# A change to a kernel

A Trainium2 kernel in raw Bass. Each change is traced through the code before it is run; then its result is given, and at the end why.

## The inputs

From the reference program:

~~~python
D_MODEL = 1024
BATCH = 1
SEQ = 512
DEPTH = 1
DEC_BATCH = 1
DEC_SEQ = 64
PAST_LEN = 128
CHUNK = 64
D_MIX = D_MODEL
POOL_WIDTH = D_MIX // 2
POOL_WINDOWS = (2, 4, 8, 16)
POOL_GROUPS = len(POOL_WINDOWS)
POOL_GROUP = POOL_WIDTH // POOL_GROUPS
POOL_HIST = max(POOL_WINDOWS) - 1
GLA_HEADS = 4
GLA_DV = (D_MIX - POOL_WIDTH) // GLA_HEADS
GLA_DK = GLA_DV // 2
GATE_RANK = 16
GATE_NORMALIZER = 16.0
N_IN = POOL_WIDTH + 2 * GLA_HEADS * GLA_DK + 2 * GLA_HEADS * GLA_DV + GATE_RANK
SPLITS = (POOL_WIDTH,
          POOL_WIDTH + GLA_HEADS * GLA_DK,
          POOL_WIDTH + 2 * GLA_HEADS * GLA_DK,
          POOL_WIDTH + 2 * GLA_HEADS * GLA_DK + GLA_HEADS * GLA_DV,
          POOL_WIDTH + 2 * GLA_HEADS * GLA_DK + 2 * GLA_HEADS * GLA_DV)
NUM_EXPERTS = 32
TOP_K = 4
EXPERT_FF = D_MODEL
SWIGLU_LIMIT = 7.0
SWIGLU_ALPHA = 1.702
MOE_BLOCK = 128
LN_EPS = 1e-5
RMS_EPS = 1e-6
kernel_name = "hybrid_pool_gla_moe_stream_step"
_drawn_inputs = setup_inputs
def setup_inputs(seed: int = 0) -> dict:
    key = jax.random.key(seed)
    ks = jax.random.split(key, 24)
    beta = (8.0 * DEPTH) ** -0.25
    nrm = lambda kk, shape, s: jax.random.normal(kk, shape, jnp.float32) * s
    return {
        "x_prompt": nrm(ks[0], (BATCH, SEQ, D_MODEL), 1.0),
        "x_sample": nrm(ks[1], (DEC_BATCH, DEC_SEQ, D_MODEL), 1.0),
        "state_pool": nrm(ks[2], (DEPTH, DEC_BATCH, POOL_HIST, POOL_WIDTH), 1.0),
        "state_gla": nrm(ks[3], (DEPTH, DEC_BATCH, GLA_HEADS, GLA_DK, GLA_DV), 1.0),
        "w_in": nrm(ks[4], (DEPTH, D_MODEL, N_IN), D_MODEL ** -0.5),
        "w_pool": nrm(ks[5], (DEPTH, POOL_GROUPS, POOL_GROUP, POOL_GROUP), POOL_GROUP ** -0.5),
        "pool_scale": 1.0 + nrm(ks[6], (DEPTH, POOL_WIDTH), 0.02),
        "w_gate_up": nrm(ks[7], (DEPTH, GATE_RANK, GLA_HEADS * GLA_DK), GATE_RANK ** -0.5),
        "b_gate": nrm(ks[8], (DEPTH, GLA_HEADS * GLA_DK), 0.01),
        "gla_norm_w": 1.0 + nrm(ks[9], (DEPTH, GLA_DV), 0.02),
        "w_out": nrm(ks[10], (DEPTH, D_MIX, D_MODEL), beta * D_MIX ** -0.5),
        "ln1_g": 1.0 + nrm(ks[11], (DEPTH, D_MODEL), 0.02),
        "ln1_b": nrm(ks[12], (DEPTH, D_MODEL), 0.01),
        "w_router": nrm(ks[13], (DEPTH, D_MODEL, NUM_EXPERTS), D_MODEL ** -0.5),
        "b_router": nrm(ks[14], (DEPTH, NUM_EXPERTS), 0.01),
        "w_gu": nrm(ks[15], (DEPTH, NUM_EXPERTS, D_MODEL, 2 * EXPERT_FF), D_MODEL ** -0.5),
        "b_gu": nrm(ks[16], (DEPTH, NUM_EXPERTS, 2 * EXPERT_FF), 0.01),
        "w_down": nrm(ks[17], (DEPTH, NUM_EXPERTS, EXPERT_FF, D_MODEL), beta * EXPERT_FF ** -0.5),
        "b_down": nrm(ks[18], (DEPTH, NUM_EXPERTS, D_MODEL), 0.01),
        "ln2_g": 1.0 + nrm(ks[19], (DEPTH, D_MODEL), 0.02),
        "ln2_b": nrm(ks[20], (DEPTH, D_MODEL), 0.01),
    }
def setup_inputs(seed=0):
    import zlib
    import numpy as np
    out = dict(_drawn_inputs(seed))
    spreads = {}
    factors = {'pool_scale': 2.768,
     'b_gate': 7.911,
     'b_router': 2.938,
     'b_gu': 8.0,
     'b_down': 8.0,
     'ln2_g': 2.834,
     'ln2_b': 5.898}
    for name, (base, spread) in spreads.items():
        noise = np.random.default_rng([zlib.crc32(name.encode()), seed]).standard_normal(out[name].shape)
        drawn = base * np.exp(spread * noise) if base else spread * noise
        out[name] = __import__('jax').numpy.asarray(drawn.astype(out[name].dtype))
    for name, factor in factors.items():
        out[name] = (out[name] * factor).astype(out[name].dtype)
    return out
~~~

## The kernel

This version passes the check below. Parts that the changes do not touch are left out, as marked.

~~~python
import concourse.bass as bass
from concourse import mybir
from contextlib import ExitStack
F32 = mybir.dt.float32
I32 = mybir.dt.int32
U32 = mybir.dt.uint32
F16 = mybir.dt.float16
ALU = mybir.AluOpType
ACT = mybir.ActivationFunctionType
AX = mybir.AxisListType
P = 128
D = 1024
KT = D // P
PROMPT, SAMPLE = 512, 64
# ... lines 15 to 20 stand in the diff
HIST = 15
GROUPS = 4
# ... lines 23 to 25 left out
E = 32
TOPK = 4
FF = 1024
BLK = 96
MAXB = -(-TOK // BLK)
SLOT = 4096
RING = 8
# ... lines 33 to 37 left out
W_UP, X_UP = 1024.0, 256.0
ROW_BUFS = 4
BUFS = 8
DOWN = 1.0 / (W_UP * X_UP)
CLAMP = 80.0 * GATE_NORM
def build(nc, x_prompt, x_sample, state_pool, state_gla, w_in, w_pool, pool_scale, w_gate_up,
# ... lines 44 to 46 left out
    with ExitStack() as ctx:
        def sem(name):
            return ctx.enter_context(nc.semaphore(name))
        ring = ctx.enter_context(nc.sbuf_tensor("ring", [P, RING * SLOT], F32))
        work = ctx.enter_context(nc.sbuf_tensor("work", [P, 20408], F32))
        bank = [ctx.enter_context(nc.psum_tensor(f"bank{i}", [P, 512], F32)) for i in range(4)]
# ... lines 53 to 60 stand in the diff
        def take(n, at=None):
            if at is None:
                at = cursor[0]
                cursor[0] += n
                assert cursor[0] <= 20408, cursor[0]
            return work[:, at:at + n]
        ident = take(P)
# ... lines 68 to 82 left out
        small = take(96)
        A = cursor[0]
# ... lines 85 to 87 left out
        qk = take(4 * TOK).rearrange("p (m t) -> p m t", m=4)
        dec_at = cursor[0]
# ... lines 90 to 96 stand in the diff
        auxT = take(8)
        wp_sb = take(GROUPS * P).rearrange("p (g d) -> p g d", g=GROUPS)
# ... lines 99 to 104 left out
        xn = ring[:, 6 * SLOT:6 * SLOT + TILES * D].rearrange("p (t d) -> p t d", t=TILES)
# ... lines 106 to 119 left out
        qb = ring[0:DK, 4608:6912].rearrange("p (h t) -> p h t", h=HEADS)
        kblT = ring[:, 6912:8064].rearrange("p (m t) -> p m t", m=2)
# ... lines 122 to 128 stand in the diff
              for i in range(2)]
        oT = take(4 * TOK, qk_at).rearrange("p (m t) -> p m t", m=4)
# ... lines 131 to 133 left out
        cursor[0] = A + 2304
# ... lines 135 to 137 left out
        hm = take(KT * BLK).rearrange("p (k s) -> p k s", k=KT)
        assert cursor[0] <= A + KT * TOK
        cursor[0] = A + KT * TOK
        hot = take(TILES * BLK // 2).bitcast(F16).rearrange("p (t s) -> p t s", t=TILES)
        slots = [take(8)[0:BLK, :] for _ in range(ROW_BUFS)]
# ... lines 143 to 163 stand in the diff
        before = take(E * (MAXB - 1))
# ... lines 165 to 178 stand in the diff
        split_done, down_read = sem("split_done"), sem("down_read")
        made = sem("made")
# ... lines 181 to 183 left out
        proj_ready, proj_out = sem("proj_ready"), sem("proj_out")
# ... lines 185 to 203 left out
        h_done, h_stored = sem("h_done"), sem("h_stored")
        hT_ready, hT_out = sem("hT_ready"), sem("hT_out")
# ... lines 206 to 216 stand in the diff
        states_out = sem("states_out")
        hot_ready, table_ready, rows_known = sem("hot_ready"), sem("table_ready"), sem("rows_known")
        table_copied, dst_found, dst_known = sem("table_copied"), sem("dst_found"), sem("dst_known")
# ... lines 220 to 223 left out
        up_free, up_clip, sig_done, gate_up = sem("up_free"), sem("up_clip"), sem("sig_done"), sem("gate_up")
        hm_done, out_ready = sem("hm_done"), sem("out_ready")
        scattered = sem("scattered")
        passed = sem("passed")
        ov_setup, ov_known, ov_pick = sem("ov_setup"), sem("ov_known"), sem("ov_pick")
        ov_place = sem("ov_place")
# ... lines 230 to 236 stand in the diff
            at = PIECES[p][3] * SLOT
            return [ring[:, at + i * SLOT // 2:at + (i + 1) * SLOT // 2].bitcast(F16)
# ... lines 239 to 245 left out
        END = {k: max(i for i, u in enumerate(units) if u[0] == k) + 1 for k in ("glr", "qk", "gk", "u", "v", "r")}
# ... lines 247 to 261 left out
        def hold(eng, s, value):
            eng.wait_ge(s, value)
            eng.sem_inc(passed, 1)
        def in_order(eng, s):
            n = [0]
            def step(ins):
                ins.then_inc(s, 1)
                n[0] += 1
                eng.wait_ge(s, n[0])
# ... lines 271 to 284 left out
        def down_done(n):
            return n * 2 + 6
        @block.sync
        def _(sp):
# ... lines 289 to 323 left out
            sp.wait_ge(o_norm, TILES)
            sp.dma_start(bguT[:, 0:E, :], b_gu).then_inc(late_in, 16)
            for e in range(E):
# ... lines 327 to 333 stand in the diff
                        sp.wait_ge(split_done, e * 16 + 4 * (i - 1))
                    load(e, i, piece_slot(e, i))
            sp.wait_ge(cnt_done, 1)
            more = sp.value_load(n_over_i[0:1, 0:1], min_val=0, max_val=E)
            with sp.If(more > 0):
                with sp.Fori(0, more) as b:
                    hold(sp, down_read, down_done(b + (E - 1)))
                    hold(sp, ov_known, b + 1)
                    e = sp.value_load(cur_i[0:1, 0:1], min_val=0, max_val=E - 1)
# ... lines 343 to 368 stand in the diff
            step = in_order(pool, pool_order)
            step(pool.memset(ident, 0.0))
            pool.affine_select(out=ident, in_=ident, compare_op=ALU.not_equal, fill=1.0, base=0,
                               pattern=[[-1, P]], channel_multiplier=1).then_inc(made, 1)
            step(pool.memset(ones, 1.0))
            pool.affine_select(out=tri, in_=ones, compare_op=ALU.is_ge, fill=0.0, base=-1,
                               pattern=[[1, P]], channel_multiplier=-1).then_inc(made, 1)
            pool.affine_select(out=causal, in_=ones[0:CHUNK, 0:CHUNK], compare_op=ALU.is_ge, fill=0.0,
                               base=0, pattern=[[1, CHUNK]], channel_multiplier=-1).then_inc(made, 1)
            pool.iota(iota1, pattern=[[1, P]], base=1, channel_multiplier=0,
                      allow_small_or_imprecise_dtypes=True).then_inc(made, 1)
            pool.iota(iota_e, pattern=[[1, E]], base=0, channel_multiplier=0,
                      allow_small_or_imprecise_dtypes=True).then_inc(made, 1)
            step(pool.memset(keep, 1.0))
            pool.memset(keep.rearrange("p (c t) -> p c t", t=CHUNK)[:, :, 0:1], 0.0).then_inc(made, 1)
# ... lines 384 to 393 stand in the diff
                pool.tensor_scalar(rcnt[:, g, :], iota1[:, 0:16], float(2 << g), None, ALU.min)\
                    .then_inc(made, 1)
# ... lines 396 to 401 stand in the diff
            pool.wait_ge(proj_ready, END["u"])
            for g in range(GROUPS):
# ... lines 404 to 425 left out
            for t in range(TILES):
                n = ROWS[t]
                pool.wait_ge(var_ready, t + 1)
                pool.tensor_tensor(small[0:n, 48 + t:49 + t], small[0:n, 48 + t:49 + t],
                                   small[0:n, 64:65], ALU.pow).then_inc(std_ready, 1)
            pool.wait_ge(states_out, 64)
# ... lines 432 to 437 stand in the diff
                      allow_small_or_imprecise_dtypes=True).then_inc(made, 1)
            def gather(m, q, q2):
                pool.wait_ge(rows_known, m + 1)
                if not isinstance(m, int):
                    hold(pool, gT_ready, m * 2)
                elif m > 0:
# ... lines 444 to 450 stand in the diff
                    pool.wait_ge(dst_known, n + 1)
                    pool.wait_ge(out_ready, n + 2)
                else:
# ... lines 454 to 474 stand in the diff
            with pool.If(more > 0):
# ... lines 476 to 485 stand in the diff
                pool.tensor_tensor(small[0:n, 48 + t:49 + t], small[0:n, 48 + t:49 + t],
                                   small[0:n, 64:65], ALU.pow).then_inc(std_ready, 1)
        @block.scalar
        def _(act):
            def evac_unit(i):
# ... lines 491 to 493 left out
                if kind == "glr":
                    ins = act.activation(glrT[:, a:a + n], pb[0:RANK, 0:n], ACT.Copy, scale=DOWN)
                elif kind == "qk":
# ... lines 497 to 503 stand in the diff
                    c = 16 + a if a < PROMPT else SEG_S + 16
                    ins = act.activation(ext[:, m, c:c + n], pb[:, 0:n], ACT.Copy, scale=DOWN)
# ... lines 506 to 598 left out
            def evac_hT(t):
# ... lines 600 to 602 left out
                for b in range(2):
                    act.wait_ge(hT_ready, 2 * t + b + 1)
                    act.activation(hT[t % 2][:, 4 * b:4 * b + 4, 0:n], banks[b][:, 0:4 * P]
                                   .rearrange("p (m t) -> p m t", m=4)[:, :, 0:n], ACT.Copy).then_inc(hT_out, 1)
# ... lines 607 to 613 stand in the diff
                act.activation(small[0:n, 16:20], small[0:n, 0:4], ACT.Exp, bias=small[0:n, 8:9],
                               accum_out=small[0:n, 20:21]).then_inc(top_exp, 1)
# ... lines 616 to 620 left out
            def hi(n, u, s, got):
                if u % 4 == 0:
                    act.wait_ge(slot_in[s], got)
                act.wait_ge(unit_used, unit_done(n, u) - BUFS)
                act.activation(whi[u % BUFS], packed(s, u), ACT.Copy, scale=W_UP).then_inc(hi_done, 1)
            def swish(n, half):
                act.wait_ge(gate_min, n * 2 + (half + 1))
                act.wait_ge(hm_done, n * 2 + (half + 2))
                act.activation(sg, g1, ACT.Sigmoid, scale=SWISH).then_inc(sig_done, 1)
# ... lines 630 to 636 stand in the diff
                   .then_inc(out_ready, 1)
            for u in range(BUFS):
                hi(0, u, piece_slot(0, u // 4), landed(0, u // 4))
            rows_hi(0, 0)
            for n in range(E):
# ... lines 642 to 646 left out
                if n + 1 < E:
# ... lines 648 to 662 stand in the diff
                with act.Fori(0, more) as b:
                    rows_hi(b + E, 0)
                    for u in range(16):
                        if u == 14:
                            swish(b + E, 0)
# ... lines 668 to 675 stand in the diff
        @block.tensor
        def _(pe):
            def mm(out, w, x, start, stop):
                return pe.matmul(out, w, x, start=start, stop=stop, skip_group_check=True)
            pe.wait_ge(made, 1)
# ... lines 681 to 905 left out
            def unit(n, u, q):
                half, which = u // 8, (u // 4) % 2
                out, free = ((gate_bank, gate_free), (up_bank, up_free))[which]
                if u == 0:
                    pe.wait_ge(gT_out, n * 2 + 2)
                if u % 4 == 0:
                    pe.wait_ge(free, n * 2 + (half + 1))
                pe.wait_ge(split_done, n * 16 + (u + 17))
                o = out[half][:, (u % 4) * BLK:(u % 4 + 1) * BLK]
                for k in range(KT):
                    mm(o, whi[u % BUFS][:, k, :], xhi[q][:, k, :], k == 0, False)
# ... lines 917 to 919 left out
            def down(n, s, got):
                if isinstance(n, int):
                    pe.wait_ge(out_ready, n + 1)
                else:
                    pe.wait_ge(last_weighed, 1)
                    pe.wait_ge(out_ready, n)
                pe.wait_ge(hm_done, n * 2 + 3)
                for k in range(KT):
                    if k % 4 == 0:
                        pe.wait_ge(hm_done, n * 2 + (k // 4 + 3))
                        pe.wait_ge(slot_in[s[k // 4]], got[k // 4])
                    w = slot(s[k // 4], 4, 1024)
                    for c in range(2):
                        last = mm(wide[1][0:BLK, c * 512:(c + 1) * 512], hm[:, k, :],
                                  w[:, k % 4, c * 512:(c + 1) * 512], k == 0, k == KT - 1)
                    if k % 4 == 3:
                        last.then_inc(down_read, 1)
            table(0, 0)
            rows(0, 0, 16, 1)
            for n in range(E):
# ... lines 940 to 945 left out
                if n + 1 == E:
# ... lines 947 to 949 left out
                    last.then_inc(gatesT_ready, 1)
                for u in range(8, 16):
                    unit(n, u, n % 2)
# ... lines 953 to 959 stand in the diff
                with pe.Fori(0, more) as b:
# ... lines 961 to 965 left out
                        unit(b + E, u, 0)
# ... lines 967 to 991 stand in the diff
            dve.wait_ge(made, MADE)
# ... lines 993 to 999 stand in the diff
                for b in range(2):
# ... lines 1001 to 1079 left out
            def state(i, c):
# ... lines 1081 to 1084 left out
                for h in range(HEADS):
                    last = dve.scalar_tensor_tensor(S_new[:, h, :], S_old[:, h, :], decay[:, h, c:c + 1],
# ... lines 1087 to 1201 left out
            def rows_of(m, q, last):
                dve.wait_ge(table_ready, m + 1)
                if last is not None:
                    dve.wait_ge(scattered, last * 16 + 16)
                if isinstance(m, int) and m == 1:
# ... lines 1207 to 1224 stand in the diff
                ub = bank[3] if half == 0 else wide[0][:, 512:1024]
                def bias(c):
# ... lines 1227 to 1271 left out
            for n in range(E):
                if n + 2 < E:
# ... lines 1274 to 1284 stand in the diff
                if n + 1 < E:
# ... lines 1286 to 1294 stand in the diff
                flat = over.rearrange("p e j -> p (e j)")
                dve.memset(val_one, 1.0).then_inc(ov_setup, 1)
                dve.wait_ge(ov_setup, 1)
                dve.tensor_tensor_scan(before, val_one, flat, 0.0, ALU.mult, ALU.add).then_inc(ov_setup, 1)
# ... lines 1299 to 1301 left out
                with dve.Fori(0, more) as b:
# ... lines 1303 to 1308 left out
                    dve.tensor_copy(cur_i, cur).then_inc(ov_known, 1)
# ... lines 1310 to 1329 stand in the diff
                                         accum_out=small[0:n, 24 + t:25 + t]).then_inc(sum_sent, 1)
                dve.wait_ge(sum_sent, t + 1)
                dve.tensor_scalar(small[0:n, 40 + t:41 + t], small[0:n, 24 + t:25 + t], -1.0 / D ** 1.5, None, ALU.mult)\
# ... lines 1333 to 1339 stand in the diff
                dve.wait_ge(std_ready, TILES + t + 1)
                dve.scalar_tensor_tensor(v, v, small[0:n, 48 + t:49 + t], b2n[0:n, :], ALU.mult, ALU.add)\
# ... lines 1342 to 1351 stand in the diff
_OUTS = [(1, 512, 1024), (1, 64, 1024), (1, 1, 15, 512), (1, 1, 4, 64, 128), (1, 1, 15, 512),
         (1, 1, 4, 64, 128)]
def kernel(**inputs):
# ... lines 1355 to 1359 left out
    laid = dict(inputs)
    laid["w_gu"] = np.asarray(inputs["w_gu"]).reshape(E, KT, P, 2, 2, 4, P).transpose(0, 4, 3, 2, 5, 1, 6)\
        .reshape(E, 4, P, SLOT)
# ... lines 1363 to 1368 stand in the diff
        args.append(nc.dram_tensor(f"in_{name}", a.shape, mybir.dt.from_np(a.dtype), kind="ExternalInput").ap())
    for i, shape in enumerate(_OUTS):
        args.append(nc.dram_tensor(f"out_{i}", shape, F32, kind="ExternalOutput").ap())
# ... lines 1372 to 1374 left out
~~~

## The check

Each version is built for the chip and then run in the instruction-level simulator with its race detector on. The run must end, and the outputs must be finite and agree with the reference within bounds. A version can fail by a data race, a semaphore race, a deadlock, NaN or inf, wrong values, a read of memory that it has not written, or a refusal by the build. The simulator fills memory that was never written with NaN and refuses most reads of bytes that still belong to an earlier tile. The race detector takes semaphore waits and drains, with what follows from them, as order. Queue order serves between TensorE's matmuls and transposes, except in the row-tile case below; on another engine it does not order a compute instruction's write after an earlier compute instruction's read, whatever the distance. It also counts as data races, when nothing orders them, two engines on one PSUM bank and 32-partition quadrant, reads included; two matmuls from different row tiles of one tiling mode into one bank and quadrant; and two Pool instructions in which different Q7 cores both read or both write the same 16 partitions, the cores being counted from each operand's start partition. A wait on an engine's compute instruction covers its earlier compute instructions. Most reads of SBUF or PSUM bytes last written under another tensor's name are refused, padding included.

## Change 1, to the kernel above

~~~diff
--- before.py
+++ after.py
@@ -15,6 +15,11 @@
 TOK = PROMPT + SAMPLE
 TILES = 5
 ROWS = [P, P, P, P, SAMPLE]
+RUN = 5
+SHORT = 3
+PLACES = PROMPT + SHORT + SAMPLE + 1
+HOLD = PLACES // RUN
+SPAN = P * RUN
 CHUNK = 64
 NCH = TOK // CHUNK
 HEADS, DK, DV = 4, 64, 128
@@ -53,8 +58,8 @@
         wide = [ctx.enter_context(nc.psum_tensor(f"wide{i}", [P, 1024], F32)) for i in range(2)]
         banks = bank + [wide[0][:, 0:512], wide[0][:, 512:1024], wide[1][:, 0:512],
                         wide[1][:, 512:1024]]
-        h_dram = nc.dram_tensor("h_rows", (TOK, D), F32, kind="Internal").ap()
-        part_dram = nc.dram_tensor("part_rows", (TOPK * TOK, D), F32, kind="Internal").ap()
+        h_dram = nc.dram_tensor("h_rows", (SPAN, D), F32, kind="Internal").ap()
+        part_dram = nc.dram_tensor("part_rows", (TOPK * SPAN, D), F32, kind="Internal").ap()
         def slot(s, a, b):
             return ring[:, s * SLOT:(s + 1) * SLOT].rearrange("p (a b) -> p a b", a=a)
         cursor = [0]
@@ -90,7 +95,7 @@
         G = take(2 * TOK).rearrange("p (m t) -> p m t", m=2)
         B = take(2 * TOK).rearrange("p (m t) -> p m t", m=2)
         X = take(2 * TOK).rearrange("p (m t) -> p m t", m=2)
-        zeros = work[:, dec_at:dec_at + D]
+        zeros = work[:, 19887:19887 + 512]
         r = take(TILES * 512).rearrange("p (t e) -> p t e", t=TILES)
         wglr = take(KT * RANK).rearrange("p (k r) -> p k r", k=KT)
         glr_hl = [take(KT * RANK // 2).bitcast(F16).rearrange("p (k r) -> p k r", k=KT) for _ in range(2)]
@@ -122,7 +127,7 @@
         pool_a = ring[:, 16384:16384 + EXTW]
         pool_b = ring[:, 16384 + EXTW:16384 + 2 * EXTW]
         attT = qd
-        bguT = take((E + 1) * 16, A + TOK).rearrange("p (e f) -> p e f", f=16)
+        bguT = take((E + 1) * 16, A + PLACES).rearrange("p (e f) -> p e f", f=16)
         pick, pick_g = [take(TOPK * E, dec_at + 3456 + i * TOPK * E).rearrange("p (k e) -> p k e", k=TOPK)
                         for i in range(2)]
         hT = [take(KT * P, A + 2304 + i * KT * P).rearrange("p (k t) -> p k t", k=KT)
@@ -143,21 +148,33 @@
         tok_i = [take(1).bitcast(I32)[0:BLK, :] for _ in range(ROW_BUFS)]
         dst_i = [take(1).bitcast(I32)[0:BLK, :] for _ in range(ROW_BUFS)]
         dst_f = take(1)[0:BLK, :]
-        tok_row = take(TOK)[0:BLK, :]
+        tok_row = take(PLACES)[0:BLK, :]
+        gatesT = work[BLK:P, cursor[0]:cursor[0] + PLACES]
         xg = take(D)[0:BLK, :]
         def half_words(n, a):
             return take(n).bitcast(F16).rearrange("p (a b) -> p a b", a=a)
-        last_hot, last_rows = work[:, A:A + TOK], work[:, A + TOK + 528:A + TOK + 528 + D]
-        assert TOK + 528 + D <= 2304
-        last_tok = small[0:BLK, 92:93]
-        xhi = [half_words(KT * BLK // 2, KT) for _ in range(2)]
-        xlo = [half_words(KT * BLK // 2, KT) for _ in range(2)]
+        def half_at(at, n):
+            return work[:, at:at + n // 2].bitcast(F16)
+        end_tok = [small[0:BLK, 92 + i:93 + i] for i in range(2)]
+        y31_hi = half_at(A, D)
+        y30_hi, y30_lo = half_at(A + PLACES + 528, D), half_at(A + PLACES + 528 + D // 2, D)
+        assert PLACES + 528 + D <= 2304 and D // 2 <= PLACES
+        hot31 = half_at(A + 2304 + 12 * BLK + KT * BLK, PLACES)
+        assert 2304 + 20 * BLK + PLACES // 2 <= KT * TOK
+        xhi0, xlo0 = [half_words(KT * BLK // 2, KT) for _ in range(2)]
+        y31_lo = half_at(cursor[0], D)
+        xhi1, xlo1 = [half_words(KT * BLK // 2, KT) for _ in range(2)]
+        xhi, xlo = [xhi0, xhi1], [xlo0, xlo1]
+        assert D // 2 <= KT * BLK
         split_w = [half_words(KT * P // 2, KT) for _ in range(2)]
-        assert cursor[0] <= dec_at
+        hot30 = half_at(cursor[0], PLACES)
+        cursor[0] += PLACES // 2
+        assert cursor[0] <= dec_at, (cursor[0], dec_at)
         cursor[0] = dec_at
         split_w += [half_words(KT * P // 2, KT) for _ in range(2 * BUFS - 2)]
         whi, wlo = split_w[:BUFS], split_w[BUFS:]
         orow_at = cursor[0]
+        bd = work[BLK:P, orow_at:orow_at + D]
         orow = take(D)[0:BLK, :]
         cur = take(2)
         cur_i = take(2).bitcast(I32)
@@ -165,14 +182,14 @@
         val_e = take(E * (MAXB - 1))
         val_b = take(E * (MAXB - 1))
         val_one = take(E * (MAXB - 1))
-        yt = ring[:, 0:TILES * D].rearrange("p (t d) -> p t d", t=TILES)
-        g2n = ring[:, TILES * D:(TILES + 1) * D]
-        b2n = ring[:, (TILES + 1) * D:(TILES + 2) * D]
-        assert (TILES + 2) * D <= 2 * SLOT
-        part = [ring[:, 2 * SLOT + j * TILES * D:2 * SLOT + (j + 1) * TILES * D]
-                .rearrange("p (t d) -> p t d", t=TILES) for j in range(TOPK - 1)]
-        part.append(work[:, dec_at:dec_at + TILES * D].rearrange("p (t d) -> p t d", t=TILES))
-        assert 2 * SLOT + 3 * TILES * D <= 6 * SLOT and dec_at + TILES * D <= orow_at
+        g2n, b2n = ring[:, 0:D], ring[:, D:2 * D]
+        def run(at):
+            return ring[:, at:at + RUN * D].rearrange("p (t d) -> p t d", t=RUN)
+        yt = run(2 * D)
+        part = [run(2 * D + RUN * D * (j + 1)) for j in range(TOPK - 1)]
+        assert 2 * D + 2 * RUN * D <= 3 * SLOT and 2 * D + 4 * RUN * D <= 6 * SLOT
+        part.append(work[:, dec_at:dec_at + RUN * D].rearrange("p (t d) -> p t d", t=RUN))
+        assert dec_at + RUN * D <= orow_at
         x_in = [sem(f"x_in{t}") for t in range(TILES)]
         small_in, later_in = sem("small_in"), sem("later_in")
         slot_in = [sem(f"slot_in{s}") for s in range(RING)]
@@ -206,11 +223,14 @@
         logit_ready, top_done, top_exp = sem("logit_ready"), sem("top_done"), sem("top_exp")
         routed, ranked = sem("routed"), sem("ranked")
         pos_ready = sem("pos_ready")
-        gatesT_ready, gatesT_out = sem("gatesT_ready"), sem("gatesT_out")
+        gatesT_ready, gatesT_out, gatesT_zero = sem("gatesT_ready"), sem("gatesT_out"), sem("gatesT_zero")
         bd_in = sem("bd_in")
         h_in, part_in = sem("h_in"), [sem(f"part_in{j}") for j in range(TOPK)]
         zeroed, tok_known = sem("zeroed"), sem("tok_known")
-        last_tok_known, last_hot_made, last_weighed = [sem(f"last_{n}") for n in ("tok_known", "hot_made", "weighed")]
+        end_tok_known, end_hot_made = sem("end_tok_known"), sem("end_hot_made")
+        bd_hi, bd_split = sem("bd_hi"), sem("bd_split")
+        y30_high, y31_high, last_weighed = sem("y30_high"), sem("y31_high"), sem("last_weighed")
+        gates_hi, gates_lo = sem("gates_hi"), sem("gates_lo")
         last_ready, sum_ready, sum_sent = sem("last_ready"), sem("sum_ready"), sem("sum_sent")
         square_done = sem("square_done")
         cnt_done = sem("cnt_done")
@@ -230,7 +250,7 @@
         acc_out, ln2_in = sem("acc_out"), sem("ln2_in")
         y_done, y_stored = sem("y_done"), sem("y_stored")
         N_SMALL, N_LATER = 6, 4
-        MADE = 8 + GROUPS + 2
+        MADE = 9 + GROUPS + 2
         PIECES = [("qk", 512, 4, 2), ("v", 1024, 5, 3), ("u", 0, 0, 4), ("r", 1536, 1, 5)]
         KINDS = [piece[0] for piece in PIECES]
         def parts(p):
@@ -327,7 +347,7 @@
                 for i in range(PER):
                     if e == 2 and i == 0:
                         sp.wait_ge(mix_ready, TILES)
-                        sp.dma_start(last_rows[BLK:P, :], b_down[0]).then_inc(bd_in, 16)
+                        sp.dma_start(bd, b_down[0]).then_inc(bd_in, 16)
                     if i < 2:
                         sp.wait_ge(down_read, e * 2 + (i + 1))
                     else:
@@ -343,26 +363,31 @@
                     for i in range(PER):
                         load(e, i, i)
                 hold(sp, down_read, down_done(more + (E - 1)))
-                hold(sp, scattered, more * 16 + 16 * (E - 1))
+                hold(sp, scattered, more * 16 + 16 * (E - 2))
             def load_rows(dst, src, done):
-                sp.dma_start(dst[:, 0:4, :], src[0:PROMPT, :].rearrange("(p t) d -> p t d", t=4)).then_inc(done, 16)
-                sp.dma_start(dst[0:SAMPLE, 4, :], src[PROMPT:TOK, :]).then_inc(done, 16)
+                sp.dma_start(dst.rearrange("p t d -> p (t d)"), src.rearrange("(p t) d -> p (t d)", t=RUN))\
+                  .then_inc(done, 16)
             sp.wait_ge(down_read, down_done(E - 2))
             load_rows(yt, h_dram, h_in)
-            sp.wait_ge(scattered, 16 * (E - 1))
+            sp.dma_start(g2n, ln2_g).then_inc(ln2_in, 16)
+            sp.dma_start(b2n, ln2_b).then_inc(ln2_in, 16)
+            sp.wait_ge(scattered, 16 * (E - 2))
             for j in range(TOPK):
                 if j + 1 < TOPK:
-                    sp.wait_ge(split_done, 16 * E + 8 + 4 * j)
+                    sp.wait_ge(split_done, 16 * E + (4, 12, 16)[j])
                 else:
                     sp.wait_ge(unit_used, unit_done(E - 1, 15))
-                load_rows(part[j], part_dram[j * TOK:(j + 1) * TOK, :], part_in[j])
-            sp.dma_start(g2n, ln2_g[0].partition_broadcast(P)).then_inc(ln2_in, 16)
-            sp.dma_start(b2n, ln2_b[0].partition_broadcast(P)).then_inc(ln2_in, 16)
-            for t in range(TILES):
+                load_rows(part[j], part_dram[j * SPAN:(j + 1) * SPAN, :], part_in[j])
+            edge = PROMPT // RUN + 1
+            for t in range(RUN):
                 sp.wait_ge(y_done, t + 1)
-                dst = y_prompt[0].rearrange("(p t) d -> p t d", t=4)[:, t, :] if t < 4 else y_sample[0]
-                sp.dma_start(dst, yt[0:ROWS[t], t, :]).then_inc(y_stored, 16)
-            sp.wait_ge(y_stored, 16 * TILES)
+                prompt = y_prompt[0, t:PROMPT:RUN, :]
+                n = len(range(t, PROMPT, RUN))
+                sp.dma_start(prompt[0:BLK, :], yt[0:BLK, t, :]).then_inc(y_stored, 16)
+                sp.dma_start(prompt[BLK:n, :], yt[BLK:n, t, :]).then_inc(y_stored, 16)
+                m = len(range(t, SAMPLE, RUN))
+                sp.dma_start(y_sample[0, t:SAMPLE:RUN, :], yt[edge:edge + m, t, :]).then_inc(y_stored, 16)
+            sp.wait_ge(y_stored, 16 * 3 * RUN)
             sp.wait_ge(states_out, 16 * 4)
         @block.gpsimd
         def _(pool):
@@ -384,10 +409,9 @@
             pool.memset(rank, 0.0).then_inc(made, 1)
             step(pool.memset(gates, 0.0))
             step(pool.memset(zeros, 0.0))
-            for t in range(TILES):
-                at = (TOPK - 1) * TOK + t * P
-                pool.dma_start(part_dram[at:at + ROWS[t], :], zeros[0:ROWS[t], :]).then_inc(zeroed, 16)
-            pool.iota(small[:, 54:54 + TILES], pattern=[[P, TILES]], base=0, channel_multiplier=1,
+            pool.iota(small[:, 54:58], pattern=[[P, 4]], base=0, channel_multiplier=1,
+                      allow_small_or_imprecise_dtypes=True).then_inc(made, 1)
+            pool.iota(small[:, 58:59], pattern=[[P, 1]], base=PROMPT + SHORT, channel_multiplier=1,
                       allow_small_or_imprecise_dtypes=True).then_inc(made, 1)
             pool.wait_ge(made, 4)
             for g in range(GROUPS):
@@ -396,6 +420,9 @@
             step(pool.memset(small[:, 64:80], -0.5))
             pool.memset(ext[:, :, 0:16], 0.0).then_inc(made, 1)
             pool.memset(ext[:, :, SEG_S:SEG_S + 1], 0.0).then_inc(made, 1)
+            pool.wait_ge(proj_out, END["qk"])
+            empty = part_dram[2 * SPAN:4 * SPAN, :].rearrange("(p a) (c n) -> p (a c) n", p=P, n=512)
+            pool.dma_start(empty, zeros.unsqueeze(1).to_broadcast([P, 20, 512])).then_inc(zeroed, 16)
             pool.wait_ge(proj_out, END["u"])
             pool.wait_ge(xT_out, 11)
             pool.wait_ge(state_T, 1)
@@ -432,6 +459,7 @@
             pool.wait_ge(h_stored, 16 * TILES)
             pool.wait_ge(mix_ready, TILES)
             step(pool.memset(xg, 0.0))
+            pool.wait_ge(zeroed, 16)
             pool.iota(val_e, pattern=[[1, E], [0, MAXB - 1]], base=0, channel_multiplier=0,
                       allow_small_or_imprecise_dtypes=True).then_inc(made, 1)
             pool.iota(val_b, pattern=[[0, E], [BLK, MAXB - 1]], base=BLK, channel_multiplier=0,
@@ -444,7 +472,7 @@
                     pool.wait_ge(gT_ready, m * 2)
                 pool.indirect_dma_start(xg, None, h_dram,
                                         bass.IndirectOffsetOnAxis(ap=tok_i[q], axis=0),
-                                        bounds_check=TOK - 1, oob_is_err=False)\
+                                        bounds_check=PLACES - 1, oob_is_err=False)\
                     .then_inc(gathered[q2], 16)
             def scatter(n, p):
                 if isinstance(n, int):
@@ -454,21 +482,17 @@
                     hold(pool, dst_known, n + 1)
                     hold(pool, out_ready, n + 1)
                 pool.indirect_dma_start(part_dram, bass.IndirectOffsetOnAxis(ap=dst_i[p], axis=0),
-                                        orow, None, bounds_check=TOPK * TOK - 1,
+                                        orow, None, bounds_check=TOPK * SPAN - 1,
                                         oob_is_err=False).then_inc(scattered, 16)
             gather(0, 0, 0)
             gather(1, 1, 1)
             for n in range(E):
                 if n + 2 < E:
                     gather(n + 2, (n + 2) % ROW_BUFS, n % 2)
-                if n == 0:
-                    pool.wait_ge(zeroed, 16 * TILES)
                 if n == 1:
-                    pool.iota(tok_row[:, 0:PROMPT], pattern=[[1, 4], [4, P]], base=0, channel_multiplier=0,
+                    pool.iota(tok_row, pattern=[[1, RUN], [RUN, HOLD]], base=0, channel_multiplier=0,
                               allow_small_or_imprecise_dtypes=True).then_inc(tok_known, 1)
-                    pool.iota(tok_row[:, PROMPT:TOK], pattern=[[1, SAMPLE]], base=PROMPT, channel_multiplier=0,
-                              allow_small_or_imprecise_dtypes=True).then_inc(tok_known, 1)
-                if n + 1 < E:
+                if n + 2 < E:
                     scatter(n, n % ROW_BUFS)
             pool.wait_ge(cnt_done, 1)
             more = pool.value_load(n_over_i[0:1, 0:1], min_val=0, max_val=E)
@@ -476,10 +500,10 @@
                 with pool.Fori(0, more) as b:
                     gather(b + E, 0, 0)
                     scatter(b + E, 0)
-                hold(pool, scattered, more * 16 + 16 * (E - 1))
-            pool.wait_ge(scattered, 16 * (E - 1))
-            for t in range(TILES):
-                n = ROWS[t]
+                hold(pool, scattered, more * 16 + 16 * (E - 2))
+            pool.wait_ge(scattered, 16 * (E - 2))
+            for t in range(RUN):
+                n = HOLD
                 pool.wait_ge(square_done, t + 1)
                 step(pool.tensor_scalar(small[0:n, 48 + t:49 + t], small[0:n, 48 + t:49 + t], LN_EPS / ALPHA ** 2,
                                         None, ALU.add))
@@ -497,7 +521,6 @@
                     ins = act.activation(qk[:, m, a:a + n], pb[:, 0:n], ACT.Copy, scale=DOWN)
                 elif kind == "gk":
                     act.wait_ge(xT_out, 11)
-                    act.wait_ge(zeroed, 16 * TILES)
                     ins = act.activation(G[:, m, a:a + n], pb[:, 0:n], ACT.Identity, bias=auxT[:, m:m + 1])
                 elif kind == "u":
                     act.wait_ge(made, MADE)
@@ -607,7 +630,8 @@
             for t in range(TILES):
                 n = ROWS[t]
                 act.wait_ge(h_done, t + 1)
-                act.dma_start(h_dram[t * P:t * P + n, :], xn[0:n, t, :]).then_inc(h_stored, 16)
+                at = t * P if t + 1 < TILES else PROMPT + SHORT
+                act.dma_start(h_dram[at:at + n, :], xn[0:n, t, :]).then_inc(h_stored, 16)
                 evac_hT(t)
                 act.wait_ge(top_done, t + 1)
                 n = ROWS[t]
@@ -630,7 +654,7 @@
             def weigh(n, p):
                 act.wait_ge(down_read, down_done(n))
                 if not isinstance(n, int):
-                    act.wait_ge(scattered, n * 16 - 16)
+                    act.wait_ge(scattered, n * 16 - 32)
                 elif n > 0:
                     act.wait_ge(scattered, n * 16)
                 act.activation(orow, wide[1][0:BLK, :], ACT.Copy, scale=slots[p][:, 5:6])\
@@ -648,15 +672,27 @@
                     rows_hi(n + 1, (n + 1) % 2)
                     for u in range(BUFS):
                         hi(n + 1, u, piece_slot(n + 1, u // 4), landed(n + 1, u // 4))
-                if n + 1 < E:
+                if n == 4:
+                    act.wait_ge(bd_in, 16)
+                    act.activation(y30_hi[BLK:P, :], bd, ACT.Copy)
+                    act.activation(y31_hi[BLK:P, :], bd, ACT.Copy).then_inc(bd_hi, 1)
+                if n + 2 < E:
                     weigh(n, n % ROW_BUFS)
+                elif n + 1 < E:
+                    act.wait_ge(down_read, down_done(n))
+                    act.activation(y30_hi[0:BLK, :], wide[1][0:BLK, :], ACT.Copy, scale=slots[n % ROW_BUFS][:, 5:6])\
+                       .then_inc(y30_high, 1)
+            act.wait_ge(gatesT_zero, 1)
             act.wait_ge(gatesT_ready, 1)
-            act.activation(last_hot[BLK:P, 0:PROMPT].rearrange("e (t p) -> e p t", t=4),
-                           bank[0][0:E, :].rearrange("e (p t) -> e p t", t=4), ACT.Copy)
-            act.activation(last_hot[BLK:P, PROMPT:TOK], bank[1][0:E, 0:SAMPLE], ACT.Copy).then_inc(gatesT_out, 1)
+            act.activation(gatesT[:, 0:PROMPT], bank[0][0:E, :], ACT.Copy).then_inc(gatesT_out, 1)
+            act.activation(gatesT[:, PROMPT + SHORT:PROMPT + SHORT + SAMPLE], bank[1][0:E, 0:SAMPLE], ACT.Copy)\
+               .then_inc(gatesT_out, 1)
+            act.wait_ge(gatesT_out, 2)
+            act.activation(hot30[BLK:P, :].rearrange("e (t p) -> e t p", t=RUN),
+                           gatesT.rearrange("e (p t) -> e t p", t=RUN), ACT.Copy).then_inc(gates_hi, 1)
             act.wait_ge(down_read, down_done(E - 1))
-            act.activation(last_rows[0:BLK, :], wide[1][0:BLK, :], ACT.Copy, scale=slots[(E - 1) % ROW_BUFS][:, 5:6])\
-               .then_inc(last_weighed, 1)
+            act.activation(y31_hi[0:BLK, :], wide[1][0:BLK, :], ACT.Copy, scale=slots[(E - 1) % ROW_BUFS][:, 5:6])\
+               .then_inc(y31_high, 1)
             act.wait_ge(cnt_done, 1)
             more = act.value_load(n_over_i[0:1, 0:1], min_val=0, max_val=E)
             with act.If(more > 0):
@@ -668,8 +704,8 @@
                         hi(b + E, u, u // 4, landed_again(b, u // 4))
                     swish(b + E, 1)
                     weigh(b + E, 0)
-            for t in range(TILES):
-                n = ROWS[t]
+            for t in range(RUN):
+                n = HOLD
                 act.wait_ge(sum_ready, t + 1)
                 act.activation(part[0][0:n, t, :], yt[0:n, t, :], ACT.Square, scale=D ** -0.5,
                                bias=small[0:n, 40 + t:41 + t], accum_out=small[0:n, 48 + t:49 + t]).then_inc(square_done, 1)
@@ -953,7 +989,7 @@
                 if n + 1 < E:
                     rows(n + 1, (n + 1) % 2, 16 * ((n + 1) // 2 + 1), min(n + 3, E))
                 down(n, [piece_slot(n, 4), piece_slot(n, 5)], [landed(n, 4), landed(n, 5)])
-            pe.wait_ge(gatesT_out, 1)
+            pe.wait_ge(gatesT_out, 2)
             pe.wait_ge(cnt_done, 1)
             more = pe.value_load(n_over_i[0:1, 0:1], min_val=0, max_val=E)
             with pe.If(more > 0):
@@ -967,25 +1003,37 @@
                     down(b + E, [4, 5], [landed_again(b, 4), landed_again(b, 5)])
                 pe.wait_ge(out_ready, more + E)
                 pe.nop().then_inc(passed, 1)
-            for t in range(TILES):
-                n = ROWS[t]
+            def half(t, lhs, rhs, start):
+                for c in range(2):
+                    mm(wide[t % 2][0:HOLD, c * 512:(c + 1) * 512], lhs[:, t * HOLD:(t + 1) * HOLD],
+                       rhs[:, c * 512:(c + 1) * 512], start, False)
+            def known(t):
                 if t >= 2:
                     pe.wait_ge(sum_sent, t - 1)
-                elif t == 1:
-                    pe.wait_ge(last_weighed, 1)
+                half(t, hot30, y30_hi, True)
+                half(t, hot30, y30_lo, False)
                 if t == 0:
-                    pe.wait_ge(part_in[TOPK - 1], 32)
+                    pe.wait_ge(part_in[TOPK - 1], 16)
                 for c in range(2):
-                    mm(wide[t % 2][0:n, c * 512:(c + 1) * 512], ident[0:n, 0:n],
-                       part[TOPK - 1][0:n, t, c * 512:(c + 1) * 512], True, False)
-                if t == 0:
-                    pe.wait_ge(last_hot_made, 1)
-                    pe.wait_ge(bd_in, 16)
-                    pe.wait_ge(last_weighed, 1)
+                    mm(wide[t % 2][0:HOLD, c * 512:(c + 1) * 512], ident[0:HOLD, 0:HOLD],
+                       part[TOPK - 1][0:HOLD, t, c * 512:(c + 1) * 512], False, False)
+            def last_known(t):
+                half(t, hot31, y31_hi, False)
                 for c in range(2):
-                    last = mm(wide[t % 2][0:n, c * 512:(c + 1) * 512], last_hot[:, t * P:t * P + n],
-                              last_rows[:, c * 512:(c + 1) * 512], False, True)
+                    last = mm(wide[t % 2][0:HOLD, c * 512:(c + 1) * 512], hot31[0:BLK, t * HOLD:(t + 1) * HOLD],
+                              y31_lo[0:BLK, c * 512:(c + 1) * 512], False, True)
                 last.then_inc(last_ready, 1)
+            pe.wait_ge(up_free, 2 * E + 2)
+            pe.wait_ge(end_hot_made, 2)
+            pe.wait_ge(gates_hi, 1)
+            pe.wait_ge(bd_split, 1)
+            known(0)
+            pe.wait_ge(gates_lo, 1)
+            pe.wait_ge(last_weighed, 1)
+            last_known(0)
+            for t in range(1, RUN):
+                known(t)
+                last_known(t)
         @block.vector
         def _(dve):
             step = in_order(dve, dve_order)
@@ -993,7 +1041,7 @@
             step(dve.reciprocal(rcnt, rcnt))
             step(dve.memset(info, 0.0))
             step(dve.tensor_scalar(info[:, :, :, 3], small[:, 54:54 + TILES].unsqueeze(2).to_broadcast([P, TILES, E + 1]),
-                                   float(TOK), None, ALU.subtract))
+                                   float(PLACES), None, ALU.subtract))
             step(dve.tensor_copy(iota16, iota1[:, 0:BLK]))
             for t in range(TILES):
                 n = ROWS[t]
@@ -1207,18 +1255,21 @@
                     step(dve.tensor_copy(count, bank[0][:, 448:448 + E]))
                 dve.tensor_copy(slots[q][:, 0:4], bank[0][0:BLK, 480:484]).then_inc(table_copied, 1)
                 dve.wait_ge(table_copied, m + 1)
-                dve.tensor_scalar(tok_i[q], slots[q][:, 3:4], W_UP, float(TOK), ALU.mult, ALU.add)\
+                dve.tensor_scalar(tok_i[q], slots[q][:, 3:4], W_UP, float(PLACES), ALU.mult, ALU.add)\
                    .then_inc(rows_known, 1)
-                dve.tensor_scalar(dst_f, slots[q][:, 3:4], W_UP, float(TOK + TOPK * TOK), ALU.mult, ALU.add)\
+                dve.tensor_scalar(dst_f, slots[q][:, 3:4], W_UP, float(PLACES + TOPK * SPAN), ALU.mult, ALU.add)\
                    .then_inc(dst_found, 1)
                 dve.tensor_tensor(slots[q][:, 5:6], slots[q][:, 0:1], slots[q][:, 1:2], ALU.add)
                 dve.wait_ge(dst_found, m + 1)
-                dve.scalar_tensor_tensor(dst_i[q], slots[q][:, 2:3], TOK * W_UP, dst_f, ALU.mult, ALU.add)\
+                dve.scalar_tensor_tensor(dst_i[q], slots[q][:, 2:3], SPAN * W_UP, dst_f, ALU.mult, ALU.add)\
                    .then_inc(dst_known, 1)
-                if isinstance(m, int) and m == E - 1:
-                    dve.wait_ge(dst_known, E)
-                    dve.tensor_scalar(last_tok, slots[q][:, 3:4], W_UP, float(TOK), ALU.mult, ALU.add)\
-                       .then_inc(last_tok_known, 1)
+                if isinstance(m, int) and m >= E - 2:
+                    dve.tensor_scalar(end_tok[m - (E - 2)], slots[q][:, 3:4], W_UP, float(PLACES), ALU.mult, ALU.add)\
+                       .then_inc(end_tok_known, 1)
+            def end_hot(i):
+                dve.wait_ge(end_tok_known, i + 1)
+                dve.tensor_scalar((hot30, hot31)[i][0:BLK, :], tok_row, end_tok[i], None, ALU.is_equal)\
+                   .then_inc(end_hot_made, 1)
             def act_half(n, half, e):
                 dve.wait_ge(unit_used, unit_done(n, 8 * half + 3))
                 gb = bank[2] if half == 0 else wide[0][:, 0:512]
@@ -1274,11 +1325,24 @@
                     onehot(n + 2, n + 2)
                 for u in range(BUFS, 14):
                     lo(n, u, piece_slot(n, u // 4))
+                    if n == E - 1 and u == BUFS + 1:
+                        dve.wait_ge(y30_high, 1)
+                        dve.scalar_tensor_tensor(y30_lo[0:BLK, :], wide[1][0:BLK, :], slots[(E - 2) % ROW_BUFS][:, 5:6],
+                                                 y30_hi[0:BLK, :], ALU.mult, ALU.subtract).then_inc(out_ready, 1)
                 act_half(n, 0, n)
                 if n + 2 < E:
                     rows_of(n + 2, (n + 2) % ROW_BUFS, n - 2 if n >= 2 else None)
                 if n == 1:
                     counts()
+                if n == 5:
+                    dve.wait_ge(bd_hi, 1)
+                    dve.tensor_tensor(y30_lo[BLK:P, :], bd, y30_hi[BLK:P, :], ALU.subtract).then_inc(bd_split, 1)
+                if n == 6:
+                    dve.memset(gatesT, 0.0).then_inc(gatesT_zero, 1)
+                if n == E - 2:
+                    dve.wait_ge(tok_known, 1)
+                    end_hot(0)
+                    end_hot(1)
                 for u in range(14, 16):
                     lo(n, u, piece_slot(n, u // 4))
                 act_half(n, 1, n)
@@ -1286,9 +1350,13 @@
                     rows_lo(n + 1, (n + 1) % 2)
                     for u in range(BUFS):
                         lo(n + 1, u, piece_slot(n + 1, u // 4))
-            dve.wait_ge(tok_known, 2)
-            dve.wait_ge(last_tok_known, 1)
-            dve.tensor_scalar(last_hot[0:BLK, :], tok_row, last_tok, None, ALU.is_equal).then_inc(last_hot_made, 1)
+            dve.wait_ge(gates_hi, 1)
+            dve.tensor_tensor(hot31[BLK:P, :].rearrange("e (t p) -> e t p", t=RUN),
+                              gatesT.rearrange("e (p t) -> e t p", t=RUN),
+                              hot30[BLK:P, :].rearrange("e (t p) -> e t p", t=RUN), ALU.subtract).then_inc(gates_lo, 1)
+            dve.wait_ge(y31_high, 1)
+            dve.scalar_tensor_tensor(y31_lo[0:BLK, :], wide[1][0:BLK, :], slots[(E - 1) % ROW_BUFS][:, 5:6],
+                                     y31_hi[0:BLK, :], ALU.mult, ALU.subtract).then_inc(last_weighed, 1)
             more = dve.value_load(n_over_i[0:1, 0:1], min_val=0, max_val=E)
             with dve.If(more > 0):
                 dve.wait_ge(made, MADE + 2)
@@ -1310,20 +1378,22 @@
                     hold(dve, ov_known, b + 1)
                     e = dve.value_load(cur_i[0:1, 0:1], min_val=0, max_val=E - 1)
                     onehot(b + E, e, cur[:, 1:2])
-                    rows_of(b + E, 0, b + (E - 2))
+                    rows_of(b + E, 0, b + (E - 3))
                     rows_lo(b + E, 0)
                     for u in range(16):
                         if u == 14:
                             act_half(b + E, 0, e)
                         lo(b + E, u, u // 4)
                     act_half(b + E, 1, e)
-            dve.wait_ge(h_in, 32)
-            for j in range(TOPK - 1):
-                dve.wait_ge(part_in[j], 32)
-                dve.tensor_tensor(yt[:, 0:4, :], yt[:, 0:4, :], part[j][:, 0:4, :], ALU.add)
-                step(dve.tensor_tensor(yt[0:SAMPLE, 4, :], yt[0:SAMPLE, 4, :], part[j][0:SAMPLE, 4, :], ALU.add))
+            def add(j):
+                dve.wait_ge(part_in[j], 16)
+                step(dve.tensor_tensor(yt[0:HOLD], yt[0:HOLD], part[j][0:HOLD], ALU.add))
+            dve.wait_ge(h_in, 16)
+            add(0)
+            add(1)
+            add(2)
             def total(t):
-                n = ROWS[t]
+                n = HOLD
                 v = yt[0:n, t, :]
                 dve.wait_ge(last_ready, t + 1)
                 dve.scalar_tensor_tensor(v, wide[t % 2][0:n, :], 1.0, v, ALU.mult, ALU.add,
@@ -1333,7 +1403,7 @@
                    .then_inc(sum_ready, 1)
                 step(dve.tensor_scalar(small[0:n, 30 + t:31 + t], small[0:n, 24 + t:25 + t], -1.0 / D, None, ALU.mult))
             def normal(t):
-                n = ROWS[t]
+                n = HOLD
                 v = yt[0:n, t, :]
                 dve.wait_ge(square_done, t + 1)
                 step(dve.scalar_tensor_tensor(v, v, small[0:n, 30 + t:31 + t], g2n[0:n, :], ALU.add, ALU.mult))
@@ -1342,10 +1412,10 @@
                    .then_inc(y_done, 1)
             dve.wait_ge(ln2_in, 32)
             total(0)
-            for t in range(1, TILES):
+            for t in range(1, RUN):
                 total(t)
                 normal(t - 1)
-            normal(TILES - 1)
+            normal(RUN - 1)
 _INS = ["x_prompt", "x_sample", "state_pool", "state_gla", "w_in", "w_pool", "pool_scale",
         "w_gate_up", "b_gate", "gla_norm_w", "w_out", "ln1_g", "ln1_b", "w_router", "b_router",
         "w_gu", "b_gu", "w_down", "b_down", "ln2_g", "ln2_b"]
@@ -1363,6 +1433,8 @@
     laid["w_down"] = np.asarray(inputs["w_down"]).reshape(E, 2, 4, P, D).transpose(0, 1, 3, 2, 4)\
         .reshape(E, 2, P, SLOT)
     laid["b_gu"] = np.asarray(inputs["b_gu"]).reshape(E, 16, P).transpose(2, 0, 1)
+    for name in ("ln2_g", "ln2_b"):
+        laid[name] = np.broadcast_to(np.asarray(inputs[name]).reshape(1, D), (P, D))
     for name in _INS:
         a = np.ascontiguousarray(laid[name])
         arrays[f"in_{name}"] = a
~~~

### Trace

1. Hunks in order.
 - Constants RUN, SHORT, PLACES, HOLD, SPAN.
 - `h_dram` becomes (SPAN, D), `part_dram` (TOPK * SPAN, D).
 - `zeros` moves to columns 19887 to 20398; `bguT` moves.
 - New `gatesT`, `y30_*`, `y31_*`, `hot30`, `hot31`, `bd`, `end_tok`; `tok_row` grows.
 - `yt`, `g2n`, `b2n`, `part` are laid out again in the ring.
 - New semaphores; MADE rises by one.
 - SP: `bd` load, whole-run loads, earlier `ln2` loads, three stores per t.
 - Pool: one zeroing DMA, split iotas, a `zeroed` wait, 30 scatters.
 - ACT: the `gk` wait on `zeroed` goes; h stores move; `bd` halves, `y30_high`, gates and `y31_high` are added.
 - PE: `known`/`last_known` tail. DVE: index constants, `end_hot`, low halves, `add`, HOLD rows.
 - Host: `ln2` broadcast.

2. Numbers. PLACES = 512+3+64+1 = 580, HOLD = 116, SPAN = 640. Place = 5p+t. Sample starts at 515 = 5*103, and `edge` = 512//5+1 = 103, which agrees. For t=0 and 1, n=103; for t=2 to 4, n=102. Stores cover prompt rows 0 to 511 exactly. Sample m is 13,13,13,13,12, total 64. The output indexing is right.

3. Made count: one iota became two, each `.then_inc(made, 1)`, so 8 becomes 9. The zero memset uses `step`. Closed.

4. Do the zero rows fit? `part_dram[2 * SPAN:4 * SPAN, :]` has 1280 rows, 10 per partition, 20 runs of 512. This matches `[P, 20, 512]`. The main-loop blocks of experts 30 and 31 are never scattered, so a token in both of them lacks ranks k=2 and 3; these two planes are the zeroed ones. Pool passes `pool.wait_ge(zeroed, 16)` before any scatter and before the later iotas. Closed. Whether some front buffer occupies 19887 onwards is in left-out lines.

5. Ring loads. Expert 30 has pieces 180 to 185, slots 4,5,6,7,0,1; expert 31 has 186 to 191, slots 2 to 7. `yt` spans 2048 to 7167, slots 0 and 1, after `down_done(E - 2)`. `part[0]` spans 7168 to 12287, slots 1 and 2. PE's wait for unit u is `n * 16 + (u + 17)`, so `16 * E + 4` means units 0 to 3 of expert 31 are split. `part[1]` reaches into slots 3 and 4 and waits for 12; `part[2]` reaches slots 4 and 5 and waits for 16. All close. `part[3]` is 5120 columns at `dec_at`, below `orow_at` = `dec_at`+7168, after the last unit.

6. Can `out_ready` stall? Scatter n waits n+2, which implies one initial increment. `weigh(0)` to `weigh(29)` bring it to 31; the DVE `y30_lo` instruction makes 32, which `down(31)` requires. That instruction waits for `y30_high`, made by ACT after `down(30)`; `down(30)` needs 31 only. It sits after `lo(31, 9)`, whose high half comes after `y30_high` on ACT. No cycle. ACT and DVE increments are ordered by `y30_high`. Overflow: `down(E)` waits 32, then `weigh` makes 33, which scatter asks for. `(b+32)*16-32` and `(b+29)*16+16` both equal 16*(b+30). Closed.

7. PSUM. PE writes `wide[0]` after `up_free` 2*E+2: use (n, half) waits 2n+half+1, so 64 finished uses make 66. `wide[1]` is rewritten by `known(1)` after `last_weighed`, which follows the DVE read, which follows the ACT read. Later trips wait `sum_sent` t-1. Closed for the printed lines.

8. New split operands. `half(hot30, y30_hi)` gives row 30 plus gates-high by bias-high; `y30_lo` adds the low parts; `hot31` with `y31_hi` adds row 31 plus gates-low by bias-high; the last takes 96 rows of `y31_lo`. Columns are t*116+p, and `tok_row` holds t+5p. `y31_lo` overlays `xhi1`/`xlo1`, 512 of 768 columns, written after expert 31's `down`; overflow uses index 0. `gatesT` lies on partitions 96 to 127 beside `xg`; its memset is covered by `gatesT_zero`, which also fills pad columns 512 to 514 and 579. Closed.

9. Who writes the pad rows of `h_dram`? ACT stores `h_dram[at:at + n, :]` with `at = t * P` for t=0 to 3, rows 0 to 511, then at 515, rows 515 to 578. Rows 512, 513, 514 and 579 to 639 get nothing. The tensor had only 576 rows before, so an unchanged line hardly fills the rest. Yet `load_rows(yt, h_dram, h_in)` reads `src.rearrange("(p t) d -> p (t d)", t=RUN)`, all 640 rows. The former code loaded only rows 0 to 575, all stored.

10. Could those rows stay unread afterwards? Places 512 to 514 are partition 102, t=2,3,4; 579 is partition 115, t=4. Both are below HOLD. `add(0)` reads `yt[0:HOLD]` together with `part[0][0:HOLD]`. Planes 0 and 1 of `part_dram` are not zeroed either, and real tokens scatter only to their own places. So the DVE takes never-written bytes from three loads. `total(2)` onwards reduces these rows too, and the ACT Square and Pool pow process them. Partitions 116 to 127 are loaded but not computed on.

11. Would this spoil a valid row? Addition and normalization are per partition and per t, and the stores skip the pads. The only cross-partition use is the identity matmul of `part[3]`, where a NaN times zero would spread, and that plane is zeroed. So the stored outputs would be right if the pad reads were tolerated. The check, however, names a read of unwritten memory as a failure, and the simulator fills such memory with NaN.

12. Remaining spaces. `hot31` ends at 2304+1920+290 = 4514, within 4608. `y30_lo` ends at A+1108+1024 = A+2132, below 2304. The `dec_at` total cannot be formed because its start lines are left out; growth is 294 columns. `small` column 93's other uses are left out.

13. Weighing. Ordering, counts and layout close where they are printed. What remains is certain on every schedule: the whole-run loads of `h_dram` and of planes 0 and 1 take rows nothing has written, first at `load_rows(yt, h_dram, h_in)`, with NaN then entering `add(0)`. The forecast is a refusal as a never-written read, with the NaN classification next. A pass would need the simulator to tolerate these DRAM pads, since no NaN reaches an output.

Verdict before the run: it reads memory that it has not written, or goes out of bounds (chance of passing: 40 in 100).

### Result

The version produced NaN or inf.

~~~text
NonfiniteError: h_rows has 65536 nan elements, 10%
~~~

## Trying a fix

Step 9 found it: the unstored rows of `h_rows` are 3 (512 to 514) plus 61 (579 to 639), and 64 * 1024 = 65536, 10% of 640 * 1024. Step 10's planes 0 and 1 of `part_dram` share the slip. Zeroing these pads keeps the whole-run loads.

~~~diff
--- before.py
+++ after.py
@@ -424,4 +424,8 @@
             empty = part_dram[2 * SPAN:4 * SPAN, :].rearrange("(p a) (c n) -> p (a c) n", p=P, n=512)
             pool.dma_start(empty, zeros.unsqueeze(1).to_broadcast([P, 20, 512])).then_inc(zeroed, 16)
+            for rows in (h_dram, part_dram[0:SPAN, :], part_dram[SPAN:2 * SPAN, :]):
+                for a, b in ((PROMPT, PROMPT + SHORT), (PLACES - 1, SPAN)):
+                    pool.dma_start(rows[a:b, :].rearrange("p (c n) -> p c n", n=512),
+                                   zeros[0:b - a, :].unsqueeze(1).to_broadcast([b - a, 2, 512])).then_inc(zeroed, 16)
             pool.wait_ge(proj_out, END["u"])
             pool.wait_ge(xT_out, 11)
@@ -460,5 +464,5 @@
             pool.wait_ge(mix_ready, TILES)
             step(pool.memset(xg, 0.0))
-            pool.wait_ge(zeroed, 16)
+            pool.wait_ge(zeroed, 16 * 7)
             pool.iota(val_e, pattern=[[1, E], [0, MAXB - 1]], base=0, channel_multiplier=0,
                       allow_small_or_imprecise_dtypes=True).then_inc(made, 1)
~~~

Six more DMAs write exactly the 64 pad rows of `h_dram` and of planes 0 and 1; the other two planes are already zeroed. Seven increments of 16 match the new wait, which precedes every gather and scatter, so the later loads follow the zeros. The rows are disjoint from the ACT stores. Risks are a race or overlap in left-out lines that the NaN hid, and the reuse of `zeros` while more DMAs read it. Chance of passing: 80 in 100.

The patched version passed the check.

The run confirms that the pads were the only fault the check saw; the patched version was not run on a chip. The patch cures it: the whole-run loads stay, and every row that they read is written. It gives up that Pool issues six more DMAs and waits for them before the gathers. The edit for planes 0 and 1 was not tested without the one for `h_dram`, so the need for it rests on the code.

## Why change 1 failed

An internal float32 DRAM tensor read whole needs a writer for each of its rows, because the check fills unwritten memory with NaN. Before the change `h_dram` had `TOK` rows and the ACT stores filled them all.

The message names no instruction. The first printed transfer that moves the unwritten rows is `load_rows(yt, h_dram, h_in)`: it reads all 640 rows, which fits the count of 65536 and the 10%, while the earlier gathers move only rows that the ACT stores filled.

By the printed code only the checker objects: empty slots index beyond `bounds_check=PLACES - 1`, and no pad value reaches a stored row. So by that code the patch changes no output that a chip would store; it gives the whole-run loads written rows to read and satisfies the check.

The trace in hindsight. The trace found the fault in steps 9 and 10, which decided the case. Step 13 put "a refusal as a never-written read" first and NaN only second; the run raised `NonfiniteError`. Its "first at `load_rows(yt, h_dram, h_in)`" fits the message: the gathers take `h_dram` as source earlier, which the trace never weighed, but they move only stored rows. Step 11 left open whether the pad reads are tolerated; for `h_dram` they are not. Planes 0 and 1 of `part_dram` had the same gaps, and the patched version fills these too. The ring and semaphore counts recompute correctly. Steps 4, 7 and 12 rested partly on left-out lines.

To carry over. When a change pads a DRAM buffer so that one large transfer can read it whole, count the rows that the stores write against the rows that this transfer reads.
